# A change to a kernel

A Trainium2 kernel in raw Bass. Each change is traced through the code before it is run; then its result is given, and at the end why.

## The inputs

From the reference program:

~~~python
D_MODEL = 1024
BATCH = 1
SEQ = 512
DEPTH = 2
N_A_LAYERS = DEPTH // 2
N_B_LAYERS = DEPTH - N_A_LAYERS
HG_HEADS = 8
HG_DIM = D_MODEL // HG_HEADS
HG_CHUNK = 32
SW_Q_HEADS = 16
SW_KV_HEADS = 4
SW_HEAD_DIM = D_MODEL // SW_Q_HEADS
SW_GROUP = SW_Q_HEADS // SW_KV_HEADS
SW_WINDOW = 128
REL_BUCKETS = 32
REL_MAX_DIST = 128
FFN_DIM = 2816
CONV_WIDTH = 3
ALPHA = (2.0 * DEPTH) ** 0.25
BETA = (8.0 * DEPTH) ** -0.25
LN_EPS = 1e-5
RMS_EPS = 1e-6
DEPTH_2 = 1
HEAD_DIM = 64
MIX_WIDTH = D_MODEL
POOL_WIDTH = MIX_WIDTH // 4
POOL_GROUPS = 4
POOL_GROUP_DIM = POOL_WIDTH // POOL_GROUPS
POOL_WINDOWS = (2, 4, 8, 16)
FOX_WIDTH = MIX_WIDTH // 2
FOX_HEADS = FOX_WIDTH // HEAD_DIM
MEM_HEADS = 4
MEM_WIDTH = MEM_HEADS * HEAD_DIM
N_MEM = 256
Q_BLOCK = 128
EPS = 1e-6
SPLIT_SIZES = (POOL_WIDTH, POOL_WIDTH, FOX_WIDTH, FOX_WIDTH, FOX_WIDTH, FOX_HEADS, FOX_WIDTH, MEM_WIDTH, MEM_WIDTH)
IN_WIDTH = sum(SPLIT_SIZES)
_drawn_inputs = setup_inputs
def setup_inputs(seed=0):
    out = dict(first_inputs(seed))
    for name, value in second_inputs(seed + 1).items():
        if name != "x":
            out[name + "_2"] = value
    return out
def setup_inputs(seed=0):
    import zlib
    import numpy as np
    out = dict(_drawn_inputs(seed))
    spreads = {}
    factors = {'hgrn_lb_logits': 4.292,
     'hgrn_gnorm_w': 8.0,
     'swa_sinks': 8.0,
     'rel_bias': 4.137,
     'ffn_conv_b': 8.0,
     'norm_g_2': 6.59,
     'pool_scale_2': 8.0,
     'fox_q_g_2': 8.0,
     'fox_k_g_2': 8.0,
     'mem_norm_g_2': 8.0,
     'mem_q_g_2': 8.0,
     'mem_k_g_2': 8.0}
    for name, (base, spread) in spreads.items():
        noise = np.random.default_rng([zlib.crc32(name.encode()), seed]).standard_normal(out[name].shape)
        drawn = base * np.exp(spread * noise) if base else spread * noise
        out[name] = __import__('jax').numpy.asarray(drawn.astype(out[name].dtype))
    for name, factor in factors.items():
        out[name] = (out[name] * factor).astype(out[name].dtype)
    return out
~~~

## The kernel

This version passes the check below. Parts that the changes do not touch are left out, as marked.

~~~python
from contextlib import ExitStack
import numpy as np
import concourse.bass as bass
from concourse import mybir
F32 = mybir.dt.float32
F32R = mybir.dt.float32r
U32 = mybir.dt.uint32
ALU = mybir.AluOpType
ACT = mybir.ActivationFunctionType
AX_X = mybir.AxisListType.X
P = 128
D = 1024
KB = D // P
T = 512
TT = T // P
# ... lines 16 to 19 left out
LEVELS = 7
SWH = 16
MEM = 256
# ... lines 23 to 59 left out
def build(nc, stream, x_t, mem_t, params, consts, masks, sinks, rel_in, w_pool, out):
# ... lines 61 to 65 left out
    with ExitStack() as ctx:
        def sb(name, shape, dt=F32, scope=ctx):
            return scope.enter_context(nc.sbuf_tensor(name, shape, dt))
        def sem(name):
            return ctx.enter_context(nc.semaphore(name))
        with ExitStack() as s:
            KK1, BB1, QQ1 = (sb(n, [P, 2, T], F32, s) for n in ("KK1", "BB1", "QQ1"))
            VV1 = sb("VV1", [P, TT, 2 * P], F32, s)
        H = sb("H", [P, KB, T])
# ... lines 75 to 81 left out
        with ExitStack() as s:
            SQH, RH = sb("SQH", [P, T], F32, s), sb("RH", [P, T], F32, s)
        with ExitStack() as s:
            MTA = sb("MTA", [P, 4, MEM], F32, s)
        MASK = sb("MASK", [P, 8, P])
        SINK = sb("SINK", [P, SWH])
        LB = sb("LB", [P, 4, 8])
        SMALL = sb("SMALL", [P, 4, 3, 4])
        PAD = sb("PAD", [P, 1])
        with ExitStack() as s:
            ST = sb("ST", [P, 2, 3 * P], F32, s)
# ... lines 93 to 97 left out
        CONVW = par["conv_w"].rearrange("p (l t a j) -> p l t a j", l=2, t=3, a=2)
        CONVB = par["conv_b"].rearrange("p (l a j) -> p l a j", l=2, a=2)
        NMAX, SUMS, SNK, RDEN = (SMALL[:, i] for i in range(4))
# ... lines 101 to 110 left out
        with ExitStack() as s:
            OH = sb("OH", [P, KB, T], F32R, s)
            OL = sb("OL", [P, KB, T], F32R, s)
            with ExitStack() as s1:
# ... lines 115 to 117 left out
                QT = sb("QT", [P, 2, 2, T], F32, s1)
                KT_ = sb("KT_", [P, 2, 2, T], F32, s1)
                SS = sb("SS", [P, 2, TT, P], F32, s1)
                VV0 = sb("VV0", [P, TT, 2 * P], F32, s1)
                KK, BB, QQ, VV = (KK0, KK1), (BB0, BB1), (QQ0, QQ1), (VV0, VV1)
            with ExitStack() as s1:
                BIAS = sb("BIAS", [P, SWH, 2 * P], F32, s1)
                KT = sb("KT", [P, 2, T], F32, s1)
                VT = sb("VT", [P, TT, 2 * P], F32, s1)
                QB = sb("QB", [P, 8, T], F32, s1)
                PL = sb("PL", [P, 3, 4, 2 * P], F32, s1)
# ... lines 129 to 142 left out
            with ExitStack() as s1:
                FBC = sb("FBC", [P, 2, 2, T], F32, s1)
                QMN = sb("QMN", [P, 2, T], F32, s1)
                KM = sb("KM", [P, 2, MEM], F32, s1)
                VM = sb("VM", [P, 2, MEM], F32, s1)
                QKN = sb("QKN", [P, 2, 2, T], F32, s1)
                VF = sb("VF", [P, TT, T], F32, s1)
# ... lines 150 to 159 left out
        with ExitStack() as s:
            MH, ML = (sb(n, [P, KB, MEM], F32R, s) for n in ("MH", "ML"))
            with ExitStack() as s1:
                TN = sb("TN", [P, KB, T], F32, s1)
# ... lines 164 to 174 left out
        with ExitStack() as s:
# ... lines 176 to 181 left out
            with ExitStack() as s1:
                MEAN = sb("MEAN", [P, T], F32, s1)
                VAR = sb("VAR", [P, T], F32, s1)
# ... lines 185 to 192 left out
        bank = [ctx.enter_context(nc.psum_tensor(f"pair{i}", [P, 2, T], F32)) for i in range(4)]
        def bk(i):
            return bank[i // 2][:, i % 2]
# ... lines 196 to 240 left out
        LAST_UNITS = [("mem", b, (2 * h, 2 * h + 1)) for b in range(2) for h in range(2)] + \
                     [("fox", j, (n,)) for j in range(4) for n in range(TT)]
# ... lines 243 to 285 left out
        def cols_of(half):
            return slice(T // 2 * half, T // 2 * half + T // 2)
# ... lines 288 to 352 left out
        def _(pool):
            def split_cols(n, raw, w, skip):
                pool.wait_ge(w_hi, hi_done(n, skip))
                for q in range(4):
                    part = slice(512 * q, 512 * q + 512)
                    pool.tensor_tensor(WL[w][:, part], RAW[raw][:, part], WH[w][:, part].bitcast(F32),
                                       ALU.subtract).then_inc(w_lo, 1)
            def split_rows(n, raw, w, skip):
# ... lines 361 to 363 left out
                for q in range(4):
                    part = slice(256 * q, 256 * q + 256)
# ... lines 366 to 385 left out
        def _(pe):
            def three(out_, wh, wl, xh, xl, start, stop, shared=False):
                pe.matmul(out_, wh, xh, start=start, stop=False, skip_group_check=shared)
                pe.matmul(out_, wh, xl, start=False, stop=False, skip_group_check=shared)
                return pe.matmul(out_, wl, xh, start=False, stop=stop, skip_group_check=shared)
# ... lines 391 to 446 left out
                                   xh[:, row, ts], xl[:, row, ts], False, done and half == 0 and k == 1, shared=half == 1)
                    return mm
                for n in (last - 1, last):
                    if idx in (0, 2):
                        pe.wait_ge(o_ready, 8 - 2 * (last - n) if idx == 0 else 16)
                    for p in LN_PAIRS[idx]:
                        lo_ready(n, p)
                        block(n, 0, 2 * p, n == last)
                        mm = block(n, 0, 2 * p + 1, n == last)
                        if n == last:
                            mm.then_inc(r_done, 1)
                for i, p in enumerate(LN_PAIRS[idx]):
                    pe.wait_ge(y_ready, 8 * idx + i + 1)
                    block(last - 1, 1, 2 * p, False)
                    block(last, 1, 2 * p, True)
                    if i == 1:
                        half_sums(idx, 0)
                    mm = block(last - 1, 1, 2 * p + 1, False)
                    if i == 3:
                        mm.then_inc(w_used, 1)
                    block(last, 1, 2 * p + 1, True).then_inc(w_used if i == 3 else r_done, 1)
            def half_sums(idx, half):
                ts = cols_of(half)
                first, second = (bk(b)[:, ts] for b in LN_SUMS[idx])
                pe.wait_ge(y_ready, 8 * idx + (8 if half else 5))
                pe.wait_ge(y_added, 2 * idx + half + 1)
                if half == 0:
                    pe.matmul(first, con["mean"], SY3[:, 0, 0], start=True, stop=True).then_inc(y_summed, 1)
                    pe.wait_ge(y2_added, 2 * idx + 1)
                    pe.matmul(second, con["mean"], SS2[:, 0, 0], start=True, stop=True).then_inc(y_summed, 1)
                    return
                for c in range(2):
                    pe.matmul(first, con["mean"], SY3[:, half, c], start=c == 0, stop=False)
                p = LN_PAIRS[idx][3]
                for m in (2 * p, 2 * p + 1):
                    mm = pe.matmul(first, con["mean"], H[:, m, ts], start=False, stop=m % 2 == 1)
                mm.then_inc(y_summed, 1)
                pe.wait_ge(y2_added, 2 * idx + half + 1)
                for c in range(2):
                    pe.matmul(second, con["mean"], SS2[:, half, c], start=c == 0, stop=False)
                pe.wait_ge(y_squared, 8 * idx + 4 * half + 4)
                for c in range(2):
                    mm = pe.matmul(second, con["mean"], SQ2[:, half, 3, c], start=False, stop=c == 1)
                mm.then_inc(y_summed, 1)
            def next_chunks(idx):
                c0 = LN_LAST[idx] + 1
                ks = [2 * p + c for p in LN_PAIRS[idx] for c in range(2)]
                banks = {c0 + c: tuple(bk(2 * pair + m) for m in range(2)) for c, pair in enumerate(LN_NEXT[idx])}
                def part(n, half, places):
                    wh, wl = wcols(slot(n))
                    ts = cols_of(half)
                    for i in places:
                        k = ks[i]
                        if half == 0 and i % 2 == 0:
                            lo_ready(n, k // 2)
                        if (half, i) == (0, 0):
                            pe.wait_ge(y_ready, 8 * idx + 6 + n - c0)
                        if i < 2 or i % 2 == 0:
                            pe.wait_ge(a_ready, 8 + 10 * idx + 5 * half + LN_MADE[i])
                        for m in range(2):
                            mm = three(banks[n][m][:, ts], wh[:, k, m * P:m * P + P], wl[:, k, m * P:m * P + P],
                                       AH[:, k, ts], AL[:, k, ts], i == 0, i == KB - 1)
                    if half == 1 and i == KB - 1:
                        mm.then_inc(w_used, 1)
                for places in ((0, 1), (2, 3)):
                    part(c0, 0, places)
                    part(c0 + 1, 0, places)
                half_sums(idx, 1)
                if idx == 1:
                    pe.wait_ge(m_added, 1)
                    pe.matmul(bk(6)[:, 0:MEM], con["mean"], MS[:, 0], start=True, stop=True).then_inc(m_summed, 1)
                part(c0, 0, range(4, 8))
                part(c0 + 1, 0, range(4, 8))
                for places in ((0, 1), (2, 3), range(4, 8)):
                    part(c0, 1, places)
                    part(c0 + 1, 1, places)
            def hgrn(it, last):
                kk, bb, qq, vv = KK[it % 2], BB[it % 2], QQ[it % 2], VV[it % 2]
                pair_a, pair_b = bank[2], bank[3]
                def level(lv):
# ... lines 527 to 537 stand in the diff
                    pe.wait_ge(level_picked, 8 * it + 1)
                    for h in range(2):
                        for c in range(TT - 1):
                            mm = pe.transpose(pair_b[:, h, c * P:c * P + P], KD[:, h, c * P:c * P + P], con["ident"])
                    mm.then_inc(kd_turned, 1)
                def chunk_states():
                    pe.wait_ge(kd_copied, it + 1)
                    pe.wait_ge(v_copied, it + 1)
                    pe.wait_ge(level_picked, 8 * it + 3)
                    for h in range(2):
                        for c in range(TT - 1):
                            mm = pe.matmul(pair_a[:, h, c * P:c * P + P], KD[:, h, c * P:c * P + P],
                                           vv[:, c, h * P:h * P + P], start=True, stop=True)
                    mm.then_inc(kv_mm, 1)
                def outputs():
                    pe.wait_ge(state_made, it + 1)
                    pe.wait_ge(level_picked, 8 * it + 8)
                    for h in range(2):
                        for c in range(TT):
                            cs = slice(c * P, c * P + P)
                            if c:
                                pe.matmul(pair_a[:, h, cs], ST[:, h, (c - 1) * P:c * P], QI[:, h, cs], start=True, stop=False)
                            mm = pe.matmul(pair_a[:, h, cs], vv[:, c, h * P:h * P + P], SS[:, h, c], start=c == 0, stop=True)
                    mm.then_inc(o_mm, 1)
                def sums():
                    pe.wait_ge(o_squared, it + 1)
                    for h in range(2):
                        mm = pe.matmul(pair_b[:, h], con["mean"], E1[:, h], start=True, stop=True)
                    mm.then_inc(o_summed, 1)
                def cols(n, banks, piece):
                    col_chunk(n, n % 2, banks, AH, AL, ks=(2 * piece, 2 * piece + 1))
                def gate(piece):
                    if piece == 0:
                        pe.wait_ge(q_made, it + 1)
                    cols(HG_G[it], (bk(0), bk(1)), piece)
                def forget(piece):
                    if piece == 0:
                        pe.wait_ge(v_copied, it + 1)
                    cols(HG_F[it + 1], (bk(2), bk(3)), piece)
                def query(piece):
                    if piece == 0:
                        pe.wait_ge(gate_made, it + 1)
                    cols(HG_Q[it + 1], (bk(0), bk(1)), piece)
                def value(piece):
                    if piece == 0:
                        pe.wait_ge(f_sig, it + 2)
                    values(it + 1, (piece,))
                def mixed(j, m):
                    if m == 0:
                        pe.wait_ge(gate_made, 4)
                    if m == 2:
                        pe.wait_ge(v_copied, 4)
                        pe.wait_ge(o_ready, 2 * j + 2)
                    row_chunk(N_HO + j, (N_HO + j) % 2, j, OH, OL, j == 0, False, ms=(m,))
                gate(0)
                if it:
                    pe.wait_ge(o_rstd, it)
                else:
                    pe.wait_ge(rows_made, 1)
                level(0)
                gate(1)
                if it:
                    pe.wait_ge(o_free, it)
                level(1)
                gate(2)
                turn_kd()
                gate(3)
                pe.wait_ge(level_picked, 8 * it + 2)
                level(2)
                if not last:
                    forget(0)
                pe.wait_ge(kd_copied, it + 1)
                level(3)
                if last:
                    mixed(0, 2)
                else:
                    forget(1)
                chunk_states()
                if last:
                    mixed(0, 3)
# ... lines 618 to 635 left out
                if last:
# ... lines 637 to 639 left out
                    sums()
# ... lines 641 to 643 left out
                else:
# ... lines 645 to 648 left out
                    sums()
# ... lines 650 to 652 left out
            def values(it, ts):
                n = HG_V[it]
                outs = [bk(2 + i // 2)[:, 256 * (i % 2):256 * (i % 2) + 256] for i in range(TT)]
# ... lines 656 to 708 left out
            def sw_value(t):
                outs = [bk(6 + i // 2)[:, 256 * (i % 2):256 * (i % 2) + 256] for i in range(TT)]
# ... lines 711 to 836 left out
            def value(part, t):
                n = N_V + part
                wh, wl = (w[slot(n)][:, :].rearrange("p (k c) -> p k c", k=4) for w in (WH, WL))
                ts = slice(t * P, t * P + P)
# ... lines 841 to 847 left out
                if t == TT - 1:
# ... lines 849 to 851 left out
            def score(i):
# ... lines 853 to 855 left out
                if kind == "mem":
                    for t, n in enumerate(tiles):
                        for x in range(2):
                            rows = slice(64 * x, 64 * x + 64)
                            mm = pe.matmul(bk(x)[:, 256 * t:256 * t + 256], QMN[rows, b, n * P:n * P + P], KM[rows, b], start=True, stop=True)
                else:
# ... lines 862 to 864 left out
                    for x in range(2):
                        rows = slice(64 * x, 64 * x + 64)
# ... lines 867 to 982 left out
        def _(act):
# ... lines 984 to 1004 left out
            act.dma_start(MASK[:, :, :], masks).then_inc(consts_in, 16)
# ... lines 1006 to 1012 left out
            act.dma_start(bias_rows.rearrange("t h j -> h t j"),
                          ROWS[:, :].unsqueeze(1).broadcast_to([SWH, P, 2 * P])).then_inc(rows_stored, 16)
            def rstd(out_, in_, scale, eps):
                act.activation(out_, in_, ACT.Ln, bias=eps, scale=scale)
                act.drain()
                return act.activation(out_, out_, ACT.Exp, scale=-0.5)
            def split_hg(n):
                split_next(n)
            def forget(it):
# ... lines 1022 to 1025 left out
                act.activation(E1[:, :, :], bank[1][:, :, :], ACT.Sigmoid).then_inc(f_sig, 1)
# ... lines 1027 to 1030 left out
            def query(it):
# ... lines 1032 to 1035 left out
                act.activation(QQ[it % 2][:, :, :], bank[0][:, :, :], ACT.Silu).then_inc(q_made, 1)
                act.preload_act_table_set("natural_log_exp_and_others")
            def gate(it):
# ... lines 1039 to 1042 left out
                act.activation(E2[:, :, :], bank[0][:, :, :], ACT.Silu).then_inc(gate_made, 1)
                act.preload_act_table_set("natural_log_exp_and_others")
            def value(it):
# ... lines 1046 to 1048 left out
                act.activation(VV[it % 2][:, :, :].rearrange("p (a b) c -> p a (b c)", a=2), bank[1][:, :, :], ACT.Copy).then_inc(v_copied, 1)
                split_hg(HG_V[it])
            def expo(it, lv):
                act.wait_ge(level_shifted, 7 * it + lv + 1)
                act.activation(DD[:, lv % 2], DD[:, lv % 2], ACT.Exp).then_inc(level_exp, 1)
# ... lines 1054 to 1061 left out
            def hgrn(it, last):
# ... lines 1063 to 1065 left out
                act.activation(KD[:, :, 0:3 * P], bank[3][:, :, 0:3 * P], ACT.Copy).then_inc(kd_copied, 1)
# ... lines 1067 to 1082 left out
                act.activation(E1[:, :, :], bank[2][:, :, :], ACT.Square).then_inc(o_squared, 1)
                act.wait_ge(o_summed, it + 1)
                rstd(E1[:, :, :], bank[3][:, :, :], float(D // P), con["eps_rms"]).then_inc(o_rstd, 1)
# ... lines 1086 to 1105 left out
            def layer_norm(idx, g, b, load=None):
# ... lines 1107 to 1137 left out
                def high(half, p):
                    ts, ms = cols_of(half), slice(2 * p, 2 * p + 2)
# ... lines 1140 to 1143 left out
                if idx == 3:
# ... lines 1145 to 1156 left out
                    act.activation(SQH[:, :].rearrange("p (t c) -> p t c", t=2), bank[0][:, :, 0:MEM], ACT.Square).then_inc(n_squared, 1)
# ... lines 1158 to 1237 left out
            def sw_expo(i):
# ... lines 1239 to 1242 left out
                for r in range(4):
                    row = PL[:, s, r]
                    ins = act.activation(row, row, ACT.Exp, bias=NMAX[:, s, r:r + 1], accum_out=SUMS[:, s, r:r + 1])
                ins.then_inc(p_exp, 1)
            def sw_query(c):
                pair = bank[1] if c == 0 else bank[3]
# ... lines 1249 to 1252 left out
            act.activation(KT[:, :, :], bank[0][:, :, :], ACT.Copy).then_inc(k_copied, 1)
# ... lines 1254 to 1256 left out
            act.activation(VT[:, :, :].rearrange("p (a b) c -> p a (b c)", a=2), bank[3][:, :, :], ACT.Copy).then_inc(v_copied_sw, 1)
            split_next(SV_CHUNK)
            for i in range(16):
# ... lines 1260 to 1264 left out
                act.activation(PT[:, i % 2].rearrange("p (x k) c -> p x (k c)", x=2), bank[1][:, :, :], ACT.Copy).then_inc(pt_ready, 1)
# ... lines 1266 to 1274 left out
            def expo(i):
# ... lines 1276 to 1279 left out
                for r in range(2 * len(tiles)):
                    row = PL2[:, s, r // 2, 256 * (r % 2):256 * (r % 2) + 256] if kind == "mem" else PL2[:, s, r, 0:keys_in(LAST_UNITS[i])]
                    ins = act.activation(row, row, ACT.Exp, bias=NMAX[:, s, r:r + 1], accum_out=SUMS[:, s, r:r + 1])
                ins.then_inc(p_exp, 1)
# ... lines 1284 to 1303 left out
            act.activation(VF[:, 0:2], bank[2][:, :, :], ACT.Copy).then_inc(fox_v, 1)
            split_next(N_V)
            act.wait_ge(w_used, N_V + 2)
            act.activation(VF[:, 2:4], bank[3][:, :, :], ACT.Copy).then_inc(fox_v, 1)
# ... lines 1308 to 1310 left out
            split_next(N_QM)
            head_rstd(1, 5)
            square_head(2, bk(3))
            head_rstd(2, 5)
            act.wait_ge(z_abs, 1)
            act.activation(FG_[:, 1], FG_[:, 1], ACT.Exp, scale=-1.0)
            act.drain()
            act.activation(FG_[:, 1], FG_[:, 1], ACT.Ln, bias=con["one"][0:8]).then_inc(z_exp, 1)
            act.wait_ge(f_made, 1)
            act.dma_start(forget_rows, FG_[:, 3]).then_inc(f_stored, 16)
            split_next(N_FG)
            expo(0)
            query_square(0)
            head_rstd(3, 5)
            key_square(0)
            act.wait_ge(f_stored, 16)
            forget_rows_of(0)
            forget_rows_of(1)
            for u in range(20):
                if u + 1 < 20:
                    expo(u + 1)
                if u in (7, 11):
                    forget_rows_of((u + 1) // 4)
                act.wait_ge(p_turned, U_LAST + u + 1)
                if u >= 2:
                    act.wait_ge(pv_mm, U_LAST + u - 1)
                w = keys_in(LAST_UNITS[u]) * len(LAST_UNITS[u][2])
                act.activation(PT2[:, u % 2, :, 0:w], bank[1][:, :, 0:w], ACT.Copy).then_inc(pt_ready, 1)
                if u == 0:
                    head_rstd(4, 5)
                if u == 1:
                    act.preload_act_table_set("silu_and_others")
                    act.wait_ge(w_used, N_GM + 1)
                    act.activation(SG[:, 0:2], bank[3][:, :, :], ACT.Silu).then_inc(sg_made, 1)
                    act.preload_act_table_set("natural_log_exp_and_others")
                    split_next(N_GM)
                if u in (2, 6, 10):
                    query_square((u + 2) // 4)
                if u in (3, 7, 11):
                    head_rstd(5 + (u - 3) // 2, 5)
                    key_square((u + 1) // 4)
                if u in (4, 8, 12):
                    head_rstd(6 + (u - 4) // 2, 5)
                if u == 5:
                    act.dma_start(WP[:, :, :], w_pool).then_inc(pool_w_loaded, 16)
                if u in (5, 9):
                    gate((u - 5) // 4, PU[:, (u - 5) // 4])
                if u == 13:
                    gate(2, SG[:, 4])
                if u == 16:
                    gate(3, SG[:, 5])
            for j in range(4):
                split_next(N_OUT + j)
            for m in range(KB):
                act.wait_ge(out_ready, m + 1)
                act.dma_start(out[:, m], H[:, m]).then_inc(stored, 16)
            act.wait_ge(stored, 16 * KB)
        @block.vector
        def _(dve):
            for m in range(KB):
                if m % 4 == 0:
                    dve.wait_ge(x_loaded[m // 4], 16)
                dve.tensor_copy(AH[:, m], H[:, m])
                dve.drain()
                dve.tensor_tensor(AL[:, m], H[:, m], AH[:, m].bitcast(F32), ALU.subtract).then_inc(a_ready, 1)
            dve.wait_ge(consts_in, 80)
            lb = par["lb"].rearrange("p (l h) -> p l h", l=2)
            dve.tensor_tensor(LB[:, 0], lb[:, 0], lb[:, 1], ALU.max)
            dve.drain()
            for i in range(2):
                ins = dve.tensor_tensor(LB[:, 2 + i], lb[:, i], LB[:, 0], ALU.subtract)
            ins.then_inc(lb_shifted, 1)
            dve.wait_ge(rel_mm, 1)
            dve.tensor_tensor(ROWS[:, :], bk(7)[0:SWH, 0:2 * P], ROWM[:, :], ALU.add).then_inc(rows_made, 1)
            dve.wait_ge(lb_exp, 1)
            dve.tensor_tensor(LB[:, 1], LB[:, 2], LB[:, 3], ALU.add)
            dve.drain()
            dve.reciprocal(LB[:, 1], LB[:, 1])
            dve.drain()
            dve.tensor_tensor(LB[:, 0], LB[:, 2], LB[:, 1], ALU.mult)
# ... lines 1391 to 1396 stand in the diff
            def split_lo(n):
                if n in BY_DVE:
                    dve.wait_ge(w_hi, hi_done(n))
                    for half in range(2):
                        part = slice(1024 * half, 1024 * half + 1024)
                        dve.tensor_tensor(WL[n % 2][:, part], RAW[n % 2][:, part], WH[n % 2][:, part].bitcast(F32),
                                          ALU.subtract).then_inc(hg_lo, 1)
            def forget(it):
                dve.wait_ge(f_sig, it + 1)
                for h in range(2):
                    col = slice(2 * it + h, 2 * it + h + 1)
                    dve.tensor_scalar(E1[:, h], E1[:, h], LB[:, 1, col], LB[:, 0, col], ALU.mult, ALU.add)
                dve.drain()
                dve.tensor_scalar(KK[it % 2][:, :, :], E1[:, :, :], -1.0, 1.0, ALU.mult, ALU.add)
                dve.drain()
                dve.tensor_scalar(E1[:, :, :], E1[:, :, :], TINY, None, ALU.max).then_inc(fg_made, 1)
            def scan(it):
                dve.wait_ge(lf_made, it + 1)
                for h in range(2):
                    ins = dve.tensor_tensor_scan(BB[it % 2][:, h], con["carry"], E1[:, h], 0.0, ALU.mult, ALU.add)
                ins.then_inc(b_made, 1)
                dve.drain()
            def shift(it, lv):
                m = 64 >> lv
                b4, d4 = halves(BB[it % 2][:, :, :], m), halves(DD[:, lv % 2], m)
                mid = b4[:, :, 0, m - 1:m].broadcast_to([P, 2 * T // (2 * m), m])
                dve.tensor_tensor(d4[:, :, 1], b4[:, :, 1], mid, ALU.subtract)
                dve.tensor_tensor(d4[:, :, 0], mid, b4[:, :, 0], ALU.subtract).then_inc(level_shifted, 1)
            def scale_qk(it, lv):
                m = 64 >> lv
                if lv == 0:
                    dve.wait_ge(q_made, it + 1)
                dve.wait_ge(level_exp, 7 * it + lv + 1)
                d4, s = halves(DD[:, lv % 2], m), lv % 2
                dve.tensor_tensor(halves(QT[:, s], m)[:, :, 1], halves(QQ[it % 2][:, :, :], m)[:, :, 1], d4[:, :, 1], ALU.mult)
                dve.tensor_tensor(halves(KT_[:, s], m)[:, :, 0], halves(KK[it % 2][:, :, :], m)[:, :, 0], d4[:, :, 0],
                                  ALU.mult).then_inc(level_made, 1)
                dve.drain()
            def pick(it, lv):
                b = 3 if lv in (0, 3, 4, 6) else 2
# ... lines 1437 to 1445 stand in the diff
                dve.tensor_tensor(KD[:, :, :].rearrange("p h (c t) -> p (h c) t", t=P),
                                  b4[:, :, P - 1:P].broadcast_to([P, 8, P]), b4, ALU.subtract).then_inc(kd_shifted, 1)
            def states(it):
                dve.wait_ge(kv_mm, it + 1)
                dve.tensor_copy(ST[:, :, 0:P], bank[2][:, :, 0:P])
                for c in range(1, TT - 1):
                    dve.drain()
                    for h in range(2):
                        ins = dve.scalar_tensor_tensor(ST[:, h, c * P:c * P + P], ST[:, h, (c - 1) * P:c * P],
                                                       EB[:, h, c * P + P - 1:c * P + P], bank[2][:, h, c * P:c * P + P],
                                                       ALU.mult, ALU.add)
                ins.then_inc(state_made, 1)
            def normalise(it):
                dve.wait_ge(o_rstd, it + 1)
                dve.tensor_tensor(E1[:, :, :], bank[2][:, :, :], E1[:, :, :], ALU.mult).then_inc(o_free, 1)
                dve.drain()
                dve.wait_ge(gate_made, it + 1)
                dve.scalar_tensor_tensor(E1[:, :, :], E1[:, :, :], par["gnorm"], E2[:, :, :], ALU.mult, ALU.mult)
                dve.drain()
                pair = slice(2 * it, 2 * it + 2)
                dve.tensor_copy(OH[:, pair], E1[:, :, :])
                dve.drain()
                for h in range(2):
                    dve.tensor_tensor(OL[:, 2 * it + h], E1[:, h], OH[:, 2 * it + h].bitcast(F32), ALU.subtract).then_inc(o_ready, 1)
            def hgrn(it, last):
                shift(it, 2)
                scale_qk(it, 1)
                pick(it, 0)
                dve.wait_ge(eb_exp, it + 1)
                if it:
                    dve.wait_ge(o_mm, it)
                dve.tensor_tensor(QI[:, :, :], QQ[it % 2][:, :, :], EB[:, :, :], ALU.mult)
                if not last:
                    split_lo(HG_F[it + 1])
                dve.wait_ge(kd_exp, it + 1)
                dve.tensor_tensor(KD[:, :, :], KD[:, :, :], KK[it % 2][:, :, :], ALU.mult).then_inc(kd_made, 1)
                shift(it, 3)
                scale_qk(it, 2)
                pick(it, 1)
                shift(it, 4)
                scale_qk(it, 3)
                pick(it, 2)
                if not last:
                    split_lo(HG_Q[it + 1])
                shift(it, 5)
                scale_qk(it, 4)
                pick(it, 3)
                states(it)
                shift(it, 6)
                scale_qk(it, 5)
                pick(it, 4)
                scale_qk(it, 6)
                if not last:
                    forget(it + 1)
                pick(it, 5)
                if not last:
                    split_lo(HG_V[it + 1])
                    scan(it + 1)
                pick(it, 6)
                if not last:
                    shift(it + 1, 0)
                pick(it, 7)
                if not last:
                    shift(it + 1, 1)
                    key_shift(it + 1)
                    scale_qk(it + 1, 0)
                    split_lo(HG_G[it + 1])
                if it == 0:
                    dve.wait_ge(rows_stored, 16)
                normalise(it)
                dve.drain()
            forget(0)
            split_lo(HG_V[0])
            scan(0)
            shift(0, 0)
            shift(0, 1)
            key_shift(0)
            split_lo(HG_G[0])
            scale_qk(0, 0)
            for it in range(4):
                hgrn(it, it == 3)
            def extra_low(n):
                i, w = EXTRAS.index(n), slot(n)
                dve.wait_ge(e_hi, i + 1)
                for half in range(2):
                    part = slice(1024 * half, 1024 * half + 1024)
                    dve.tensor_tensor(WL[w][:, part], RAW[w][:, part], WH[w][:, part].bitcast(F32),
                                      ALU.subtract).then_inc(e_lo, 1)
            def layer_norm(idx):
# ... lines 1535 to 1538 left out
                def both(ap):
                    return ap.unsqueeze(1).broadcast_to([P, 2, T // 2])
                def add(half, i):
# ... lines 1542 to 1548 left out
                    dve.scalar_tensor_tensor(y, y, ALPHA, bank[at[2 * pairs[i]] // 2][:, :, cols_of(half)],
                                             ALU.mult, ALU.add).then_inc(y_ready, 1)
                def block_sum(half, i):
                    dve.drain()
                    ins = dve.tensor_tensor(SY3[:, half], block_of(0, half) if i == 1 else SY3[:, half], block_of(i, half), ALU.add)
                    if half and i == 2:
                        ins.then_inc(y_added, 1)
                def square_sum(half, i):
                    dve.wait_ge(y_squared, 8 * idx + 4 * half + i + 1)
                    dve.drain()
                    ins = dve.tensor_tensor(SS2[:, half], SQ2[:, half, 0] if i == 1 else SS2[:, half], SQ2[:, half, i], ALU.add)
                    if half and i == 2:
                        ins.then_inc(y2_added, 1)
# ... lines 1562 to 1585 left out
                def low(half, i):
                    p, ts = pairs[i], cols_of(half)
                    for c in ((0, 1), (1, 2)) if i == 0 else ((0, 2),):
                        dve.wait_ge(ah_ready, 10 * idx + 5 * half + (c[1] if i == 0 else i + 2))
                        ms = slice(2 * p + c[0], 2 * p + c[1])
                        dve.tensor_tensor(AL[:, ms, ts], H[:, ms, ts], AH[:, ms, ts].bitcast(F32), ALU.subtract).then_inc(a_ready, 1)
                def gained(half, p):
# ... lines 1593 to 1595 left out
                    for m in (2 * p, 2 * p + 1):
                        ins = dve.scalar_tensor_tensor(TN[:, m, ts], H[:, m, ts], par["norm_g"][:, m:m + 1], VAR[:, ts], ALU.mult, ALU.mult)
                    ins.then_inc(t_made, 1)
                def last_low(half, p):
                    ts, ms = cols_of(half), slice(2 * p, 2 * p + 2)
# ... lines 1601 to 1682 left out
            def ffn(layer, n_in, first):
                def conv(out_, src, ab, j):
                    for c in range(2):
                        blk = bass.ds(2 * j + c, 1)
                        tap = [CONVW[:, layer, t, ab, blk] for t in range(3)]
                        dve.tensor_scalar(out_[:, c], src[:, c], tap[2], CONVB[:, layer, ab, blk], ALU.mult, ALU.add)
                    for d in (1, 2):
                        dve.drain()
                        for c in range(2):
                            blk = bass.ds(2 * j + c, 1)
                            ins = dve.scalar_tensor_tensor(out_[:, c, d:T], src[:, c, 0:T - d], CONVW[:, layer, 2 - d, ab, blk],
                                                           out_[:, c, d:T], ALU.mult, ALU.add)
                    return ins
                def unit(j, pair_a, pair_b):
                    dve.drain()
                    dve.wait_ge(w_used, n_in + 1 + 2 * j)
                    conv(CA, bank[pair_a], 0, j).then_inc(u_read, 1)
# ... lines 1700 to 1702 left out
                    conv(CA, bank[pair_b], 1, j).then_inc(u_read, 1)
# ... lines 1704 to 1728 left out
            def sw_logits(i):
# ... lines 1730 to 1734 left out
                sink = SINK3[:, b // 4, :, b % 4].unsqueeze(2).broadcast_to([P, 2, 2])
# ... lines 1736 to 1741 left out
                for t in range(2):
                    lo = P if tiles[t] == 0 else 0
                    dve.scalar_tensor_tensor(rows[:, :, t, lo:], bank[0][:, :, 256 * t + lo:256 * t + 256], SCALE, bias[:, :, lo:],
# ... lines 1745 to 1751 left out
            def sw_weights(i):
# ... lines 1753 to 1758 left out
                for r in range(4):
                    ins = dve.tensor_scalar(PL[:, s, r], PL[:, s, r], RDEN[:, s, r:r + 1], None, ALU.mult)
                ins.then_inc(p_ready, 1)
# ... lines 1762 to 1786 left out
            for half in range(2):
                ms = slice(4 * half, 4 * half + 4)
# ... lines 1789 to 1793 left out
            for x in range(2):
                ins = dve.scalar_tensor_tensor(KM[:, x], bank[0][:, x, 0:MEM], par["mem_kg"], RH[:, x * MEM:x * MEM + MEM], ALU.mult, ALU.mult)
            ins.then_inc(n_made, 1)
            def head_norm(i, b, gain, out_):
                dve.wait_ge(n_rstd, i + 1)
                dve.scalar_tensor_tensor(out_, bk(b), gain, RH[:, :], ALU.mult, ALU.mult).then_inc(n_made, 1)
# ... lines 1800 to 1810 left out
            dve.tensor_tensor_scan(FG_[:, 3], con["one"][0:8].broadcast_to([8, T]), FG_[:, 2], 0.0, ALU.mult, ALU.add).then_inc(f_made, 1)
# ... lines 1812 to 1844 left out
            def logits(i):
# ... lines 1846 to 1853 left out
                if kind == "mem":
                    dve.tensor_scalar(rows, bank[0][:, :, :], SCALE, None, ALU.mult)
# ... lines 1856 to 1858 left out
                else:
                    if tiles[0] == 0:
                        dve.wait_ge(f_bcast[b % 2], 16 * (b // 2 + 1))
                    dve.scalar_tensor_tensor(rows, bank[0][:, :, 0:w], SCALE, FBC[:, b % 2, :, 0:w], ALU.mult, ALU.subtract)
                    dve.drain()
                    diag = rows[:, :, w - P:w]
                    dve.tensor_tensor(diag, diag, con["causal"].unsqueeze(1).broadcast_to([P, 2, P]), ALU.add)
                    dve.drain()
                    dve.tensor_reduce(nmax, rows, AX_X, ALU.max, negate=True).then_inc(l_ready, 1)
            def weights(i):
# ... lines 1869 to 1873 left out
                for r in range(n_rows):
                    row = PL2[:, s, r // 2, w * (r % 2):w * (r % 2) + w] if kind == "mem" else PL2[:, s, r, 0:w]
                    ins = dve.tensor_scalar(row, row, RDEN[:, s, r:r + 1], None, ALU.mult)
                ins.then_inc(p_ready, 1)
# ... lines 1878 to 1933 left out
def constants():
# ... lines 1935 to 1951 left out
    for lv in range(LEVELS):
        m = 64 >> lv
        masks[:, lv] = (s // (2 * m) == t // (2 * m)) & (s % (2 * m) < m) & (t % (2 * m) >= m)
# ... lines 1955 to 1964 left out
def kernel(**inputs):
# ... lines 1966 to 1971 left out
    q_, f_, i_, g_ = 0, 1024, 2048, 3072
    order = [(f_, 0), (q_, 0), (i_, 0)]
    for hp in range(3):
        order += [(g_, hp), (f_, hp + 1), (q_, hp + 1), (i_, hp + 1)]
# ... lines 1976 to 2039 left out
~~~

## The check

Each version is built for the chip and then run in the instruction-level simulator with its race detector on. The run must end, and the outputs must be finite and agree with the reference within bounds. A version can fail by a data race, a semaphore race, a deadlock, NaN or inf, wrong values, a read of memory that it has not written, or a refusal by the build. The simulator fills memory that was never written with NaN and refuses most reads of bytes that still belong to an earlier tile.

## Change 1, to the kernel above

~~~diff
--- before.py
+++ after.py
@@ -527,11 +527,17 @@
                     out_ = pair_b if lv in (0, 3, 4, 6) else pair_a
                     if lv < LEVELS:
                         pe.wait_ge(level_made, 7 * it + lv + 1)
+                    m = 64 >> lv
                     for h in range(2):
                         for c in range(TT):
                             cs = slice(c * P, c * P + P)
-                            k_, q_ = (KT_[:, lv % 2, h, cs], QT[:, lv % 2, h, cs]) if lv < LEVELS else (kk[:, h, cs], qq[:, h, cs])
-                            mm = pe.matmul(out_[:, h, cs], k_, q_, start=True, stop=True)
+                            if lv < 2:
+                                for b in range(0, P, 2 * m):
+                                    early, late = (slice(c * P + b + x, c * P + b + x + m) for x in (0, m))
+                                    mm = pe.matmul(out_[b:b + m, h, late], KT_[:, lv % 2, h, early], QT[:, lv % 2, h, late], start=True, stop=True)
+                            else:
+                                k_, q_ = (KT_[:, lv % 2, h, cs], QT[:, lv % 2, h, cs]) if lv < LEVELS else (kk[:, h, cs], qq[:, h, cs])
+                                mm = pe.matmul(out_[:, h, cs], k_, q_, start=True, stop=True)
                     mm.then_inc(level_mm, 1)
                 def turn_kd():
                     pe.wait_ge(kd_made, it + 1)
@@ -1391,6 +1397,7 @@
             dve.drain()
             dve.tensor_scalar(LB[:, 1], LB[:, 0], -1.0, 1.0, ALU.mult, ALU.add)
             dve.memset(SS[:, :, :, :], 0.0)
+            dve.memset(bank[2][32:64, :, :], 0.0)
             dve.memset(QT[:, :, :, :], 0.0)
             dve.memset(KT_[:, :, :, :], 0.0)
             dve.drain()
@@ -1437,9 +1444,17 @@
                 dve.drain()
                 dve.wait_ge(level_mm, 8 * it + lv + 1)
                 dve.memset(PAD[:, :], 0.0)
-                for h in range(2):
-                    ins = dve.copy_predicated(SS[:, h], MASK[:, lv:lv + 1].bitcast(U32).broadcast_to([P, TT, P]),
-                                              bank[b][:, h].rearrange("p (c t) -> p c t", t=P))
+                if lv < LEVELS:
+                    m = 64 >> lv
+                    keys = P - m if lv < 1 else P
+                    sums = bank[b][0:keys, :, :].rearrange("p h (c b d m) -> p (h c) b d m", c=TT, d=2, m=m)[:, :, :, 1]
+                    kept = SS[0:keys].rearrange("p h c (b d m) -> p (h c) b d m", d=2, m=m)[:, :, :, 1]
+                    mask = MASK[0:keys, lv:lv + 1].bitcast(U32).rearrange("p o (b d m) -> p o b d m", d=2, m=m)[:, :, :, 1]
+                    ins = dve.copy_predicated(kept, mask.broadcast_to([keys, 2 * TT, 64 // m, m]), sums)
+                else:
+                    for h in range(2):
+                        ins = dve.copy_predicated(SS[:, h], MASK[:, lv:lv + 1].bitcast(U32).broadcast_to([P, TT, P]),
+                                                  bank[b][:, h].rearrange("p (c t) -> p c t", t=P))
                 ins.then_inc(level_picked, 1)
             def key_shift(it):
                 b4 = BB[it % 2][:, :, :].rearrange("p h (c t) -> p (h c) t", t=P)
~~~

### Trace

1. The hunks, in the diff's order.
 - PE `level(lv)`: for `lv < 2` the full 128x128 product per (h, c) becomes blocks `out_[b:b + m, h, late]`. It touches bank[3] (level 0), bank[2] (level 1), `KT_`, `QT` and `level_mm`.
 - DVE set-up: `dve.memset(bank[2][32:64, :, :], 0.0)` is added before the existing memsets and drain.
 - DVE `pick`: for `lv < LEVELS` there is one `copy_predicated` over the late columns of both heads, on `keys` partitions. It touches SS, MASK, bank[2], bank[3] and `level_picked`. Level 7 keeps the old form.

2. PE level 0. m = 64 and `range(0, 128, 128)` gives b = 0.
 - For c = 0, early = 0:64 and late = 64:128. For c = 3, early = 384:448 and late = 448:512.
 - `KT_[:, 0, h, early]` is [128, 64] and `QT[:, 0, h, late]` is [128, 64], so the output is [64, 64] at partitions 0:64. Those shapes agree.
 - The trips number 2 x 4 x 1 = 8. `mm` is the last one, and `mm.then_inc(level_mm, 1)` still adds one. The Trainium skill says MATMULs complete in program order, so the last one covers the rest.

3. PE level 1. m = 32 and `range(0, 128, 64)` gives b = 0 and 64.
 - For c = 0, b = 0: early 0:32, late 32:64, output partitions 0:32.
 - For c = 0, b = 64: early 64:96, late 96:128, output partitions 64:96.
 - For c = 3, b = 64: early 448:480, late 480:512, partitions 64:96. There are 16 matmuls and one increment.
 - Output starts of 0 and 64 with M = 32 are legal column tiles. The contraction still starts at partition 0 over 128 rows, so all blocks use the same row tile. Different column tiles in one bank are permitted by the Trainium skill's PSUM page.

4. Could `start=True` on each small block harm its neighbours? It clears written bits over the bank and its quadrants, but not data. Every block is a complete sum with `stop=True`, so none accumulates later and the data of earlier blocks stays.

5. Are the operands of the blocks ready? `scale_qk` writes `halves(QT[:, s], m)[:, :, 1]` and `halves(KT_[:, s], m)[:, :, 0]`, exactly the late queries and early keys that the blocks use. `pe.wait_ge(level_made, 7 * it + lv + 1)` stands before them: 1 and 2 in iteration 0, 22 and 23 in iteration 3.

6. The added memset. It writes four-byte values to PSUM from VectorE, on partitions 32:64, which is one quadrant. That is legal.
 - Can PE be in bank[2] at that time? The first printed PE use is `level(1)` in iteration 0. It waits for `level_made` 2, and that increment comes from DVE behind the `dve.drain()` that follows the memset. That closes the order for the printed uses. Warm-up work on this bank, if any, is in left-out lines.

7. The shapes of the new pick. The PSUM view [keys, 2, 512] becomes [keys, 8, b, 2, m]. Head stride 512 equals 4 x 128, so (h c) merges.
 - Level 0 gives [64, 8, 1, 64]. Level 1 gives [128, 8, 2, 32]. Level 6 gives [128, 8, 64, 1].
 - SS has the same element layout, and the mask [keys, 1, b, m] broadcasts to [keys, 8, 64 // m, m].
 - Only one tensor input is in PSUM; the mask is in SBUF. All operands start at partition 0.

8. Does skipping the early columns lose anything? `constants()` sets the mask only where `t % (2 * m) >= m`, which is the d = 1 half. For level 0 it also needs `s % 128 < 64`, so partitions 0:64 suffice. The selected values are unchanged.

9. Does pick 0 read only written bytes? It reads bank[3] partitions 0:64 and columns 64:128 of each chunk. Step 2 writes all of these, and `dve.wait_ge(level_mm, 8 * it + lv + 1)` orders them.

10. Does pick 1 read only written bytes in iteration 0? `keys = P - m if lv < 1 else P` gives keys = 128. The read covers bank[2] partitions 0:128, columns 32:64 and 96:128 of every chunk. Sources by quadrant:
 - 0:32: columns 32:64 come from the b = 0 matmul; 96:128 from none.
 - 32:64: all zeros from the new memset.
 - 64:96: columns 96:128 come from the b = 64 matmul; 32:64 from none.
 - 96:128: no matmul and no memset at all.

 In the old code the full level-1 matmul wrote all 128 partitions first.

11. Could something earlier have filled bank[2]? The printed chunks before this point use other pairs: forget and value are in bank[1], query and gate in bank[0]. The bias product is read from `bk(7)`. `states` and `o_mm` use bank[2] only after level 1, because `chunk_states` waits for `level_picked` 8 * it + 3. So at pick 1 of iteration 0 the fourth quadrant was written by nobody on the printed lines. From iteration 1 onward it holds old finite data.

12. Does the mask protect the read? For level 1 it is zero on partitions 96:128, since s % 64 >= 32 there, so no NaN would enter SS. The values would therefore stay right if a masked read is tolerated. But `copy_predicated` takes the whole `sums` operand, and the access itself reaches never-written PSUM, which the check lists as a failure. The zeroing of 32:64, equally masked out, serves only such reads, and it leaves 96:128 uncovered.

13. Slot reuse and counts. Level 2 still waits for `level_picked` 8 * it + 2 before overwriting bank[2]. Levels 2 to 6 also write all 128 partitions in full, so picks 2 to 6 read written bytes. `level_picked` still rises by one per pick, eight per iteration, and its increment hangs on the sole copy. Stale entries in `QT` and `KT_` at levels 2 to 6 stay in unselected products, because channels alone are summed.

14. Weighing. Orders, semaphore counts, legality and selected values all hold. The one fault is pick 1 in iteration 0, which reads bank[2] partitions 96:128 (and two unwritten column sets in 0:32 and 64:96) before any write. It is on every schedule. The forecast is a refused read of never-written PSUM; the remaining doubt is whether a masked-out element counts as read, or whether a left-out line fills the bank.

Verdict before the run: it reads memory that it has not written, or goes out of bounds (chance of passing: 20 in 100).

### Result

The version read memory that it had not written, or went out of bounds.

~~~text
RuntimeError: Attempt to read data for psum tensor pair2 (id: 3) accessed memory that's partially uninitialized
~~~

## Trying a fix

Steps 10 and 12 found this: pair2 is `bank[2]`, read by pick 1 in iteration 0. The added memset covers only 32:64. A repair must write 96:128 and the two bare column sets; clearing the whole pair once supplies all three, whereas lowering `keys` leaves the column sets.

~~~diff
--- before.py
+++ after.py
@@ -1398,5 +1398,5 @@
             dve.tensor_scalar(LB[:, 1], LB[:, 0], -1.0, 1.0, ALU.mult, ALU.add)
             dve.memset(SS[:, :, :, :], 0.0)
-            dve.memset(bank[2][32:64, :, :], 0.0)
+            dve.memset(bank[2][:, :, :], 0.0)
             dve.memset(QT[:, :, :, :], 0.0)
             dve.memset(KT_[:, :, :, :], 0.0)
~~~

Every element that pick 1 reads is now either zeroed or written by a level-1 block, and the mask still discards the zeros. The memset stays before `dve.drain()` and `level_made`, so PE's first printed write to `bank[2]` remains behind it; no count changes. Pick 0 needs no memset, since its blocks fill its whole read. The remaining risk is a left-out PE use of `bank[2]` during set-up, which is unlikely given that the message found unwritten bytes there. Chance of passing: 88 in 100.

The patched version passed the check.

The pass confirms that filling `bank[2]` removes the refused read and that the wider memset collides with no left-out use of the bank in the simulator; the patched version was not run on a chip. It writes every byte the read covers before the read, adds no wait and keeps all of the change. The mask drops every added zero, so the values stored in SS are the same and the patch only quiets the check. It keeps the read of masked bytes. The try's "A repair must write" is too strong: `pick` could instead copy just the written blocks at level 1, as it already does at level 0.

## Why change 1 failed

The message bears out the deciding rule: to the simulator a masked `copy_predicated` still reads its whole source. In the kernel before the change, the full level-1 matmul wrote every partition and column before the pick.

Only the checker objects, by the code: every unwritten element is masked out, so old PSUM bytes would not reach SS. The PSUM page says a kernel starts with whatever the previous kernel on that core left there.

The trace in hindsight. The forecast before the run was right, and steps 10 and 11 decided it. Step 1 is false in a small point: "added before the existing memsets and drain"; the new memset stands after that of SS and before those of `QT` and `KT_`. It changes nothing, since the drain still follows. In step 13 "the sole copy" is right for picks 0 to 6 alone: pick 7 keeps two copies, and the increment hangs on the last, as before the change. The result settles both doubts of step 14: masked elements count as read, and no left-out line had filled all the bytes read. Steps 6 and 11 rested partly on left-out lines. The patched version showed no second fault.

To carry over. When full-tile matmuls are cut down to the useful blocks, compare each later read's partitions and columns, block by block, with what was written in the first iteration; a mask over the rest does not exempt the read from this simulator's check.
